# A change to a kernel

A Trainium2 kernel in raw Bass. Each change is traced through the code before it is run; then its result is given, and at the end why.

## The inputs

From the reference program:

~~~python
D_MODEL = 2048
BATCH = 1
SEQ = 256
DEPTH = 2
N_A_LAYERS = DEPTH // 2
N_B_LAYERS = DEPTH - N_A_LAYERS
GLA_HEADS = 4
GLA_QK_DIM = D_MODEL // 2
GLA_V_DIM = D_MODEL
GLA_DK = GLA_QK_DIM // GLA_HEADS
GLA_DV = GLA_V_DIM // GLA_HEADS
GLA_GATE_RANK = 16
GLA_GATE_TAU = 16.0
GLA_CHUNK = 64
GLA_IN_DIM = 2 * GLA_QK_DIM + 2 * GLA_V_DIM + GLA_GATE_RANK
SB_HEADS = 16
SB_HEAD_DIM = D_MODEL // SB_HEADS
SB_DIM = SB_HEADS * SB_HEAD_DIM
SB_Q_BLOCK = 128
D_FF = 4 * D_MODEL
N_MOD = 6
DEEPNORM_ALPHA = (2.0 * DEPTH) ** 0.25
DEEPNORM_BETA = (8.0 * DEPTH) ** -0.25
LN_EPS = 1e-5
RMS_EPS = 1e-5
kernel_name = "yoco_gla_stickbreaking_deepnorm_adaln"
_drawn_inputs = setup_inputs
def setup_inputs(seed: int = 0) -> dict:
    key = jax.random.key(seed)
    ks = jax.random.split(key, 24)
    def nrm(k, shape, std):
        return jax.random.normal(k, shape, jnp.float32) * std
    d = D_MODEL
    gla_col_scale = jnp.concatenate([
        jnp.ones((2 * GLA_QK_DIM,), jnp.float32),
        jnp.full((GLA_V_DIM,), DEEPNORM_BETA, jnp.float32),
        jnp.ones((GLA_V_DIM + GLA_GATE_RANK,), jnp.float32)])
    kv_col_scale = jnp.concatenate([
        jnp.ones((SB_DIM,), jnp.float32), jnp.full((SB_DIM,), DEEPNORM_BETA, jnp.float32)])
    return {
        "x": nrm(ks[0], (BATCH, SEQ, d), 1.0),
        "c": nrm(ks[1], (BATCH, d), 1.0),
        "ada_w": nrm(ks[2], (DEPTH, d, N_MOD * d), 0.1 * d ** -0.5),
        "ada_b": nrm(ks[3], (DEPTH, N_MOD * d), 0.01),
        "ln_g": 1.0 + nrm(ks[4], (DEPTH, 2, d), 0.02),
        "ln_b": nrm(ks[5], (DEPTH, 2, d), 0.02),
        "gla_w_in": nrm(ks[6], (N_A_LAYERS, d, GLA_IN_DIM), d ** -0.5) * gla_col_scale,
        "gla_w_gate_up": nrm(ks[7], (N_A_LAYERS, GLA_GATE_RANK, GLA_QK_DIM), GLA_GATE_RANK ** -0.5),
        "gla_b_gate": nrm(ks[8], (N_A_LAYERS, GLA_QK_DIM), 0.5),
        "gla_norm_g": 1.0 + nrm(ks[9], (N_A_LAYERS, GLA_DV), 0.02),
        "gla_w_out": nrm(ks[10], (N_A_LAYERS, GLA_V_DIM, d), DEEPNORM_BETA * GLA_V_DIM ** -0.5),
        "kv_ada_w": nrm(ks[11], (d, 2 * d), 0.1 * d ** -0.5),
        "kv_ada_b": nrm(ks[12], (2 * d,), 0.01),
        "w_kv": nrm(ks[13], (d, 2 * SB_DIM), d ** -0.5) * kv_col_scale,
        "sb_w_q": nrm(ks[14], (N_B_LAYERS, d, SB_DIM), d ** -0.5),
        "sb_w_out": nrm(ks[15], (N_B_LAYERS, SB_DIM, d), DEEPNORM_BETA * SB_DIM ** -0.5),
        "mlp_w1": nrm(ks[16], (DEPTH, d, D_FF), d ** -0.5),
        "mlp_b1": nrm(ks[17], (DEPTH, D_FF), 0.02),
        "mlp_w2": nrm(ks[18], (DEPTH, D_FF, d), DEEPNORM_BETA * D_FF ** -0.5),
        "mlp_b2": nrm(ks[19], (DEPTH, d), 0.02),
    }
def setup_inputs(seed=0):
    import zlib
    import numpy as np
    out = dict(_drawn_inputs(seed))
    spreads = {}
    factors = {'ada_b': 4.379,
     'gla_norm_g': 25.36,
     'kv_ada_w': 4.094,
     'kv_ada_b': 25.624,
     'mlp_b1': 4.353,
     'mlp_b2': 2.965}
    for name, (base, spread) in spreads.items():
        noise = np.random.default_rng([zlib.crc32(name.encode()), seed]).standard_normal(out[name].shape)
        drawn = base * np.exp(spread * noise) if base else spread * noise
        out[name] = __import__('jax').numpy.asarray(drawn.astype(out[name].dtype))
    for name, factor in factors.items():
        out[name] = (out[name] * factor).astype(out[name].dtype)
    return out
~~~

## The kernel

This version passes the check below. Parts that the changes do not touch are left out, as marked.

~~~python
import concourse.bass as bass
import numpy as np
from concourse import mybir
from collections import defaultdict
from contextlib import ExitStack
P = 128
D = 2048
SEQ = 256
TOK = SEQ // P
KT = D // P
FF = 4 * D
RANK = 16
TAU = 16.0
CHUNK = 64
# ... lines 15 to 19 left out
SB_H = 16
DH = D // SB_H
ALPHA = 4.0 ** 0.25
EPS = 1e-5
TW = 1024
SW = 512
# ... lines 26 to 60 left out
Z_AT = [T0["ak"] + 15 + 6 * p for p in range(SB_H // 2)]
HEAD_AT = [T0["av"] + 8 * (p // 2) + 12 + p % 2 for p in range(SB_H // 2)]
# ... lines 63 to 67 left out
def build_kernel(nc, tiles, mods, c_t, x_rows, mod_b, ln_t, b1_t, bg_t, w_gl, wgu, normg_t, ln_rows, b2_rows, out):
# ... lines 69 to 71 left out
    with ctx:
        def sb(name, shape, dt=F32):
            return ctx.enter_context(nc.sbuf_tensor(name, shape, dt))
        def sem(name):
            return ctx.enter_context(nc.semaphore(name))
        raw = sb("raw", [P, RING, TW])
        w_hi = sb("w_hi", [P, RING, TW], F32R)
        w_lo = sb("w_lo", [P, RING, TW], F32R)
        mod_w = sb("mod_w", [P, 2, D])
        cs = sb("cs", [P, D])
        X = sb("X", [P, TOK, D])
        h_hi = sb("h_hi", [P, KT, SEQ], F32R)
        h_lo = sb("h_lo", [P, KT, SEQ], F32R)
        R = sb("R", [P, 8 * D])
        G = sb("G", [P, D])
# ... lines 87 to 94 stand in the diff
        mod_t = sb("mod_t", [P, N_MODT])
        mod_bt = sb("mod_bt", [P, N_MODT])
        lnt = sb("lnt", [P, 4 * 2 * KT])
        b1t = sb("b1t", [P, 2 * FF // P])
        bgt = sb("bgt", [P, GJ])
        normg = sb("normg", [P, GLA_DV // P])
        coef = sb("coef", [P, 4, KT])
        coef2 = sb("coef2", [P, 4, KT])
        c_col = sb("c_col", [P, 2, KT])
        g_col = sb("g_col", [P, KT])
        stats = sb("stats", [P, TOK, 4, 6])
        mv = sb("mv", [P, TOK, 2])
        rstd = sb("rstd", [P, 8])
        ssq = sb("ssq", [P, 8])
        eps = sb("eps", [P, 1])
        ps = ctx.enter_context(nc.psum_tensor("ps", [P, 8, 512], F32))
# ... lines 111 to 116 left out
        SC = R[:, kk_at[NCH]:kk_at[NCH] + D].rearrange("p (h s t) -> p h s t", h=GLA_H, s=TOK)
# ... lines 118 to 120 left out
        glT = S[0:RANK, TW:TW + SEQ]
# ... lines 122 to 124 left out
        decay = sb("decay", [P, GJ, NCH])
        kT = R[:, 0:2 * D].rearrange("p (h t) -> p h t", h=SB_H)
        aV = R[:, 2 * D:4 * D].rearrange("p (a d) -> p a d", a=TOK)
        qT = R[:, 4 * D:6 * D].rearrange("p (h t) -> p h t", h=SB_H)
        ZW = SEQ + P
        wk = [[R[:, 6 * D + (2 * a + b) * 2 * ZW:6 * D + (2 * a + b + 1) * 2 * ZW].rearrange("p (h c) -> p h c", h=2)
# ... lines 131 to 135 left out
        raw_loaded = [sem(f"raw_loaded{i}") for i in range(RING)]
        mod_loaded = [sem(f"mod_loaded{i}") for i in range(2)]
        c_loaded, x_loaded, setup_loaded = sem("c_loaded"), sem("x_loaded"), sem("setup_loaded")
        ln_loaded, b2_loaded, out_stored = sem("ln_loaded"), sem("b2_loaded"), sem("out_stored")
        lead_loaded = [sem(f"lead_loaded{i}") for i in range(LEAD_BUFS)]
        consts_made, sc_cleared = sem("consts_made"), sem("sc_cleared")
        c_diag, c_spread, diag_made = sem("c_diag"), sem("c_spread"), sem("diag_made")
        mod_b_loaded, gl_loaded = sem("mod_b_loaded"), sem("gl_loaded")
        xt_copied, lead_coef, gl_done = sem("xt_copied"), sem("lead_coef"), sem("gl_done")
        hi_ready, lo_ready, tile_used, mod_done = sem("hi_ready"), sem("lo_ready"), sem("tile_used"), sem("mod_done")
        c_ln, c_log, c_sig, cs_ready = sem("c_ln"), sem("c_log"), sem("c_sig"), sem("cs_ready")
        coef_ready, xn_ready, x_updated = sem("coef_ready"), sem("xn_ready"), sem("x_updated")
        h_turned, h_full, h_hi_ready, h_lo_ready = (sem(n) for n in ("h_turned", "h_full", "h_hi_ready", "h_lo_ready"))
        rows_copied, blocks_turned = sem("rows_copied"), sem("blocks_turned")
        turned_act, turned_dve, squared = sem("turned_act"), sem("turned_dve"), sem("squared")
        src_hi, src_lo = sem("src_hi"), sem("src_lo")
        g_made, g_spread, g_copied = sem("g_made"), sem("g_spread"), sem("g_copied")
        var_ready, rstd_ready = sem("var_ready"), sem("rstd_ready")
        act_step, dve_step = sem("act_step"), sem("dve_step")
        gl_copied, gate_done, gate_sum = sem("gl_copied"), sem("gate_done"), sem("gate_sum")
        gate_ln, bc_ready, decay_ready = sem("gate_ln"), sem("bc_ready"), sem("decay_ready")
# ... lines 157 to 164 stand in the diff
            return {H_GLAO: 6 + pr % 2, H_KV: 4 + pr % 2}.get(occ, 4 + pr % 4)
        HALF_AT = {2 * i: i for i in range(HALF_BODY_MODS)}
        def mod_positions(per_body):
            return {j: i for i, j in enumerate(MOD_AT[per_body])}
        CONSTS, SETUP = 11, 80
        GATE_BANK = [4, 2, 4, 2]
        HALF_END = [[T0[n] + k * (h + 1) for h in range(2)] for n, k in (("go", 16), ("d0", 64), ("ao", 16), ("d1", 64))]
        LN_LOADS = [32, 64, 96, 128]
        @block.sync
        def _(sp):
# ... lines 175 to 213 left out
            for half in range(2):
                for tok in range(TOK):
                    cols = slice(half * TW, (half + 1) * TW)
                    sp.wait_ge(x_updated, 3 + TOK * half + tok + 1)
                    sp.dma_start(out[tok * P:(tok + 1) * P, cols], X[:, tok, cols]).then_inc(out_stored, 16)
            sp.wait_ge(out_stored, 16 * 2 * TOK)
        @block.gpsimd
        def _(pool):
            nc.gpsimd.memset(ident[:], 0.0).then_inc(diag_made, 1)
            nc.gpsimd.memset(ones[:], 1.0).then_inc(diag_made, 1)
            pool.wait_ge(diag_made, 2)
            nc.gpsimd.affine_select(out=ident[:], in_=ident[:], compare_op=ALU.not_equal, fill=1.0, base=0,
                                    pattern=[[-1, P]], channel_multiplier=1).then_inc(diag_made, 1)
# ... lines 227 to 246 stand in the diff
            nc.gpsimd.memset(SC, 0.0).then_inc(sc_cleared, 1)
            def load_rows(l):
                pool.dma_start(Bg[l], ln_rows[l, 0, :, :]).then_inc(ln_loaded, 16)
                pool.dma_start(Bb[l], ln_rows[l, 1, :, :]).then_inc(ln_loaded, 16)
            def load_b2(layer):
                pool.wait_ge(squared, 16 * (layer + 1))
                pool.dma_start(S[:], b2_rows[layer, :, :]).then_inc(b2_loaded, 16)
# ... lines 254 to 258 left out
            pool.wait_ge(a_exp, SB_H // 2)
# ... lines 260 to 264 left out
        def _(act):
            steps = [0]
            def link(ins):
                steps[0] += 1
                ins.then_inc(act_step, 1)
                act.wait_ge(act_step, steps[0])
# ... lines 271 to 288 left out
                def f():
                    act.wait_ge(tile_used, done)
                    if s is not None:
                        act.wait_ge(blocks_turned, s)
                    nc.scalar.activation(dst, ps[:, 2 * par:2 * par + 2, :], ACT.Copy).then_inc(rows_copied, 1)
# ... lines 294 to 296 left out
            def relu(s, i, layer, first=False):
                def f():
                    act.wait_ge(blocks_turned, s + 1)
                    if not (first and layer == 0):
                        act.wait_ge(squared, 16 * layer + i)
                    for blk in range(4):
                        col = 64 * layer + 4 * i + blk
                        ins = nc.scalar.activation(turned_buf[:, blk * SEQ:(blk + 1) * SEQ], ps[:, 6 + blk // 2, (blk % 2) * SEQ:(blk % 2 + 1) * SEQ],
                                                   ACT.Relu, bias=b1t[:, bass.ds(col, 1)])
                    ins.then_inc(turned_act, 1)
                return f
            def keep_turned(s, dst, scale=1.0):
                def f():
                    act.wait_ge(blocks_turned, s + 1)
                    nc.scalar.activation(dst, ps[:, 6:8, :].rearrange("p a n -> p (a n)"), ACT.Copy, scale=scale)\
                      .then_inc(turned_act, 1)
# ... lines 313 to 335 left out
                def f():
                    h_full_pair(occ, pr, co)
                    h_split_pair(occ, pr, used)
# ... lines 339 to 346 left out
            def gate_rows(occ, r):
                def f():
                    bank = GATE_BANK[occ]
                    if occ == 0:
                        act.wait_ge(blocks_turned, N_GLA_TURNED)
                    act.wait_ge(g_spread, 2 * occ + r + 1)
                    nc.scalar.activation(G[:, r * TW:(r + 1) * TW], ps[:, bank:bank + 2, :].rearrange("p a n -> p (a n)"), ACT.Copy)\
                      .then_inc(g_copied, 1)
                return f
            def norm_scale(occ, t=None):
                for tok in range(TOK):
# ... lines 358 to 361 left out
                    nc.scalar.activation(rstd[:, tok:tok + 1], rstd[:, tok:tok + 1], ACT.Exp, scale=-0.5).then_inc(rstd_ready, 1)
# ... lines 363 to 370 left out
            nc.scalar.activation(c_col[:, 1, :], c_col[:, 1, :], ACT.Exp).then_inc(c_sig, 1)
            act.wait_ge(c_spread, 1)
            nc.scalar.activation(cs[:], ps[:, 0:4, :].rearrange("p a n -> p (a n)"), ACT.Copy).then_inc(cs_ready, 1)
            act.wait_ge(consts_made, CONSTS)
# ... lines 375 to 389 left out
            def gl_out():
                act.wait_ge(gl_done, 1)
                nc.scalar.activation(glT, ps[0:RANK, 6, 0:SEQ], ACT.Copy).then_inc(gl_copied, 1)
# ... lines 393 to 402 left out
            def decays1():
                act.wait_ge(bc_ready, 1)
                nc.scalar.activation(flat(gEq), bc_f, ACT.Exp, scale=1.0 / TAU).then_inc(decay_ready, 1)
                nc.scalar.activation(decay[:], bc_f.rearrange("p (j n t) -> p j n t", j=GJ, t=CHUNK)[:, :, :, CHUNK - 1],
                                     ACT.Exp, scale=1.0 / TAU).then_inc(decay_ready, 1)
            def decays2():
                nc.scalar.activation(flat(gEki), bc_f, ACT.Exp, scale=-1.0 / TAU).then_inc(decay_ready, 1)
            def decays3():
                act.wait_ge(bc_ready, 2)
                nc.scalar.activation(flat(gEks), tmp_f, ACT.Exp, scale=1.0 / TAU).then_inc(decay_ready, 1)
            def v_out(i, dst, t):
                return rows_out(t + ST * (i + 1), i % 2, dst[:, :, i * SW:(i + 1) * SW])
            def scores_out():
                act.wait_ge(scores_done, 1)
                act.wait_ge(sc_cleared, 1)
                nc.scalar.activation(SC[:, :, 0, P:SEQ], ps[:, 4:8, P:SEQ], ACT.Copy).then_inc(scores_copied, 1)
            K, V, RR, O = T0["gq1"], T0["gv"], T0["gr"], T0["go"]
            rows3 = lambda v: v.rearrange("p (a n) -> p a n", a=TOK)
            for j, (bank, dst) in enumerate(((2, gla_rows[1]), (0, gla_rows[0]), (4, gla_rows[2]))):
                def f(j=j, bank=bank, dst=dst):
                    act.wait_ge(tile_used, K - LEAD_TILES + j + 1)
                    nc.scalar.activation(rows3(dst), ps[:, bank:bank + 2, :], ACT.Copy).then_inc(rows_copied, 1)
# ... lines 425 to 436 left out
                def f():
                    act.wait_ge(o_done, h + 1)
                    for tok in range(TOK):
                        link(nc.scalar.activation(o_junk, ps[:, 4 + tok, :], ACT.Square, accum_out=ssq[:, 2 * h + tok:2 * h + tok + 1]))
                return f
            def o_out(h):
                def f():
                    two = slice(2 * h, 2 * h + 2)
                    link(nc.scalar.activation(rstd[:, two], ssq[:, two], ACT.Ln, scale=1.0 / GLA_DV, bias=eps[:]))
                    link(nc.scalar.activation(rstd[:, two], rstd[:, two], ACT.Exp, scale=-0.5))
                    for tok in range(TOK):
                        ins = nc.scalar.activation(gO[:, tok, h * GLA_DV:(h + 1) * GLA_DV], ps[:, 4 + tok, :], ACT.Identity,
                                                   scale=rstd[:, 2 * h + tok:2 * h + tok + 1])
                    ins.then_inc(o_copied, 1)
                return f
            def r_abs(i):
                def f():
                    act.wait_ge(tile_used, RR + ST * (i + 1))
                    if i:
                        act.wait_ge(o_ready, i)
                    else:
                        act.wait_ge(blocks_turned, N_GLA_TURNED)
                    link(nc.scalar.activation(staged(), ps[:, 2 * (i % 2):2 * (i % 2) + 2, :], ACT.Abs))
                return f
            def r_exp(i):
                return lambda: link(nc.scalar.activation(rows_buf, rows_buf, ACT.Exp, scale=-1.0))
            def r_log1p(i):
                return lambda: nc.scalar.activation(rows_buf, rows_buf, ACT.Ln, bias=1.0).then_inc(r_ln, 1)
            def r_gate(i):
                def f():
                    act.wait_ge(r_log, i + 1)
                    nc.scalar.activation(rows_buf, rows_buf, ACT.Exp).then_inc(r_sig, 1)
# ... lines 469 to 481 left out
            def mlp(layer):
# ... lines 483 to 493 left out
                def split_src(kt, slot, m, made):
                    def f():
                        act.wait_ge(tile_used, m)
                        act.wait_ge(squared, 16 * layer + made)
                        nc.scalar.activation(h_hi[:, slot:slot + 2, :], R[:, bass.ds(kt * SEQ, 2 * SEQ)].rearrange("p (a t) -> p a t", a=2),
                                             ACT.Copy).then_inc(src_hi, 1)
# ... lines 500 to 515 left out
            for i in range(8):
                t = Q + 8 * i
                dst, scale = (qT, DH ** -0.5) if i < 4 else (kT, 1.0)
# ... lines 519 to 522 left out
            for pr in range(PAIRS):
                H[Q + 27 + pr].append(h_pair(H_KV, pr, co=coef, used=Q + 24 + pr + 1))
            for i in range(4):
                H[V + 8 * i + 10].append(v_out(i, aV, V))
            def z_part(p):
                def f():
                    if p < 2:
# ... lines 530 to 544 stand in the diff
                    act.wait_ge(head_done, p + 1)
                    nc.scalar.activation(qT[:, 2 * p:2 * p + 2, :], ps[:, 6 + p % 2, :].rearrange("p (a t) -> p a t", a=2), ACT.Copy)\
                      .then_inc(head_kept, 1)
                return f
            def o_split(p):
                def f():
                    act.wait_ge(head_kept, p + 1)
                    act.wait_ge(tile_used, V + 24 + p + 1)
                    nc.scalar.activation(h_hi[:, 2 * p:2 * p + 2, :], qT[:, 2 * p:2 * p + 2, :], ACT.Copy).then_inc(head_hi, 1)
# ... lines 554 to 560 stand in the diff
            for i in range(1, 8):
                body(Q + BODY * i)
            norm_scale(2, T0["u1"])
            mlp(1)
        @block.vector
        def _(dve):
            steps = [0]
            def link(ins):
                steps[0] += 1
                ins.then_inc(dve_step, 1)
                dve.wait_ge(dve_step, steps[0])
            def split_tile(t, slot, first=False):
# ... lines 573 to 575 left out
                nc.vector.tensor_tensor(w_lo[:, slot, :], raw[:, slot, :], w_hi[:, slot, :].bitcast(F32), ALU.subtract)\
                  .then_inc(lo_ready, 1)
            def mod_tile(a, buf, loaded, lap):
                dve.wait_ge(loaded, 16 * lap)
                nc.vector.scalar_tensor_tensor(buf, buf, 1.0, cs[:], ALU.mult, ALU.mult,
# ... lines 581 to 598 left out
            def make_coef(co, scale, shift, ln):
                sc, sh = MOD[scale], MOD[shift]
                dve.wait_ge(mod_done, max(sc, sh) + KT)
                link(nc.vector.tensor_tensor(co[:, 2, :], mod_t[:, sc:sc + KT], mod_bt[:, sc:sc + KT], ALU.add))
                link(nc.vector.tensor_tensor(co[:, 1, :], mod_t[:, sh:sh + KT], mod_bt[:, sh:sh + KT], ALU.add))
                g, b = lnt[:, 2 * ln * KT:(2 * ln + 1) * KT], lnt[:, (2 * ln + 1) * KT:(2 * ln + 2) * KT]
                link(nc.vector.scalar_tensor_tensor(co[:, 3, :], co[:, 2, :], 1.0, b, ALU.add, ALU.mult))
                link(nc.vector.tensor_tensor(co[:, 1, :], co[:, 1, :], co[:, 3, :], ALU.add))
                nc.vector.scalar_tensor_tensor(co[:, 0, :], co[:, 2, :], 1.0, g, ALU.add, ALU.mult).then_inc(coef_ready, 1)
            def h_pair(occ, pr):
                dve.wait_ge(h_hi_ready, PAIRS * occ + pr + 1)
                full = turned_buf[:, (pr % 2) * 512:(pr % 2 + 1) * 512]
                nc.vector.tensor_tensor(h_lo[:, 2 * pr:2 * pr + 2, :], full.rearrange("p (a t) -> p a t", a=2),
                                        h_hi[:, 2 * pr:2 * pr + 2, :].bitcast(F32), ALU.subtract).then_inc(h_lo_ready, 1)
# ... lines 613 to 615 left out
            def gate_column(occ, name):
                g = MOD[name]
                dve.wait_ge(mod_done, g + KT)
                nc.vector.scalar_tensor_tensor(g_col[:], mod_t[:, g:g + KT], 1.0, mod_bt[:, g:g + KT], ALU.add, ALU.add).then_inc(g_made, 1)
            def residual(occ, half, tok, alpha, ns=(0, 1)):
                bank = {(0, 0): 0, (0, 1): 4, (1, 0): 2, (1, 1): 6}[half, tok] + ns[0]
                at, width = half * TW + ns[0] * SW, len(ns) * SW
                cols = slice(at, at + width)
# ... lines 624 to 660 left out
            def update_piece(l, q, mult):
                tok, cols = q // 2, slice((q % 2) * TW, (q % 2 + 1) * TW)
                def f():
                    if q == 0 and mult:
                        dve.wait_ge(ln_loaded, LN_LOADS[l])
                        dve.wait_ge(h_turned, PAIRS * {0: H_M0, 1: H_KV, 2: H_M1}[l] + PAIRS)
                        dve.wait_ge(xn_ready, 4 * (l + 1))
                    row = (Bg if mult else Bb)[l][:, cols]
                    ins = nc.vector.tensor_tensor(X[:, tok, cols], X[:, tok, cols], row, ALU.mult if mult else ALU.add)
                    if q == 3 and not mult:
                        ins.then_inc(x_updated, 1)
                    else:
                        link(ins)
# ... lines 674 to 681 left out
            nc.vector.scalar_tensor_tensor(c_col[:, 1, :], c_col[:, 0, :], 0.0, c_col[:, 1, :], ALU.min, ALU.subtract).then_inc(c_log, 1)
# ... lines 683 to 685 left out
            nc.vector.tensor_tensor(S[:].rearrange("p (j n) -> p j n", n=P), ident[:].unsqueeze(1).to_broadcast([P, KT, P]),
                                    c_col[:, 0, :].unsqueeze(2).to_broadcast([P, KT, P]), ALU.mult).then_inc(c_diag, 1)
# ... lines 688 to 691 left out
            def lead_h(pr):
                dve.wait_ge(h_hi_ready, pr + 1)
                nc.vector.tensor_tensor(h_lo[:, 2 * pr:2 * pr + 2, :], xT[:, 2 * pr:2 * pr + 2, :],
                                        h_hi[:, 2 * pr:2 * pr + 2, :].bitcast(F32), ALU.subtract).then_inc(h_lo_ready, 1)
            def lead_tile(t):
                split_tile(t, t % RING, first=t < RING)
            for pr in range(PAIRS + 1):
# ... lines 699 to 705 left out
                if pr < PAIRS:
# ... lines 707 to 709 left out
                    nc.vector.tensor_tensor(coef[:, 1, kts], mod_t[:, a + 2:a + 4], mod_bt[:, a + 2:a + 4], ALU.add).then_inc(lead_coef, 1)
            g3 = lambda v: v.rearrange("p (j t) -> p j t", j=GJ)
            chunks = lambda v: v.rearrange("p (c t) -> p c t", t=CHUNK)
            def gate_logits():
                dve.wait_ge(gate_done, 1)
                dve.wait_ge(setup_loaded, SETUP)
                nc.vector.tensor_tensor(g3(bc_f), ps[:, 4:8, :].rearrange("p a (b t) -> p (a b) t", b=2),
                                        bgt[:].unsqueeze(2).to_broadcast([P, GJ, SEQ]), ALU.add).then_inc(gate_sum, 1)
# ... lines 718 to 721 left out
            def running_sums():
                nc.vector.tensor_tensor_scan(bc_f, reset_f, tmp_f, 0.0, ALU.mult, ALU.add).then_inc(bc_ready, 1)
            def sums_to_end():
                dve.wait_ge(bc_ready, 1)
                nc.vector.tensor_tensor(chunks(tmp_f), chunks(bc_f)[:, :, CHUNK - 1:CHUNK].to_broadcast([P, GJ * NCH, CHUNK]),
                                        chunks(bc_f), ALU.subtract).then_inc(bc_ready, 1)
            def gla_keys(i):
                def f():
                    dve.wait_ge(blocks_turned, i + 1)
                    dve.wait_ge(decay_ready, 4)
                    turned = ps[:, 6:8, :].rearrange("p a (b t) -> p (a b) t", b=2)
                    js = slice(4 * i, 4 * i + 4)
                    for n in range(NCH):
                        c = slice(n * CHUNK, (n + 1) * CHUNK)
                        ins = nc.vector.tensor_tensor(KK[n][:, js, c], turned[:, :, c], gEki[:, js, c], ALU.mult)
                        if n + 1 < NCH:
                            ins = nc.vector.tensor_tensor(KK[n + 1][:, js, c], turned[:, :, c], gEks[:, js, c], ALU.mult)
                    ins.then_inc(turned_dve, 1)
# ... lines 740 to 747 left out
                def f():
                    dve.wait_ge(blocks_turned, 2 + i + 1)
                    turned = ps[:, 6:8, :].rearrange("p a n -> p (a n)")
                    js = slice(4 * i, 4 * i + 4)
                    nc.vector.scalar_tensor_tensor(gqd[:, js, :].rearrange("p j t -> p (j t)"), turned, GLA_DK ** -0.5,
                                                   gEq[:, js, :].rearrange("p j t -> p (j t)"), ALU.mult, ALU.mult)\
                      .then_inc(turned_dve, 1)
                return f
            def scores_masked_out():
                dve.wait_ge(scores_copied, 1)
                for st in range(TOK):
# ... lines 759 to 762 left out
                    ins = nc.vector.tensor_tensor(SC[:, :, st, st * P + CHUNK:(st + 1) * P], ps[:, 4:8, hi],
# ... lines 764 to 772 left out
            def r_logit(i):
                def f():
                    rows = rows_buf.rearrange("p (a n) -> p a n", a=TOK)
                    dve.wait_ge(r_ln, i + 1)
                    nc.vector.scalar_tensor_tensor(rows, r_rows(i), 0.0, rows, ALU.min, ALU.subtract).then_inc(r_log, 1)
                return f
            def r_times_sig(i):
                def f():
                    rows = rows_buf.rearrange("p (a n) -> p a n", a=TOK)
                    dve.wait_ge(r_sig, i + 1)
                    nc.vector.tensor_tensor(rows, r_rows(i), rows, ALU.mult).then_inc(r_taken, 1)
                return f
            def o_gate(i):
                def f():
                    o = gO[:, :, i * SW:(i + 1) * SW]
                    dve.wait_ge(r_taken, i + 1)
                    dve.wait_ge(o_copied, i + 1)
                    nc.vector.tensor_tensor(o, o, rows_buf.rearrange("p (a n) -> p a n", a=TOK), ALU.mult).then_inc(o_ready, 1)
# ... lines 791 to 805 left out
            def mlp(layer):
                up, down, s, l = T0[f"u{layer}"], T0[f"d{layer}"], TURNED0[f"u{layer}"], 2 * layer
                def square(i):
                    def f():
                        dve.wait_ge(turned_act, s - N_GLA_TURNED + i + 1)
                        nc.vector.tensor_tensor(R[:, bass.ds(i * TW, TW)], turned_buf, turned_buf, ALU.mult).then_inc(squared, 1)
# ... lines 812 to 823 left out
                def split_src(kt, slot, m, made):
                    def f():
                        dve.wait_ge(src_hi, m)
                        dve.wait_ge(squared, 16 * layer + made)
                        nc.vector.tensor_tensor(h_lo[:, slot:slot + 2, :], R[:, bass.ds(kt * SEQ, 2 * SEQ)].rearrange("p (a t) -> p a t", a=2),
                                                h_hi[:, slot:slot + 2, :].bitcast(F32), ALU.subtract).then_inc(src_lo, 1)
                    return f
                def bias_rows():
# ... lines 832 to 834 left out
                    link(nc.vector.tensor_tensor(S[:], S[:], G[:], ALU.mult))
                def add_bias(tok):
                    return lambda: link(nc.vector.scalar_tensor_tensor(X[:, tok, :], X[:, tok, :], ALPHA, S[:], ALU.mult, ALU.add))
# ... lines 838 to 853 left out
            h_start(H_Q, Q)
            H[Q + 17].append(lambda: gate_column(2, "g_a1"))
            for pr in range(PAIRS):
                H[Q + 28 + pr].append(lambda pr=pr: h_pair(H_KV, pr))
            update_hooks(1, K + 5)
            def z_part(p):
                def f():
# ... lines 861 to 876 stand in the diff
                    dve.wait_ge(head_hi, p + 1)
                    nc.vector.tensor_tensor(h_lo[:, 2 * p:2 * p + 2, :], qT[:, 2 * p:2 * p + 2, :],
                                            h_hi[:, 2 * p:2 * p + 2, :].bitcast(F32), ALU.subtract).then_inc(head_lo, 1)
# ... lines 880 to 886 stand in the diff
            run(Q, skip=PRE)
            for i in range(1, 8):
                run(Q + BODY * i)
            make_coef(coef, "sc_m1", "sh_m1", 2)
            normalise(2, ALPHA, T0["u1"], H_M1)
            mlp(1)
            last_parts(3, 1.0)
            dve.wait_ge(ln_loaded, LN_LOADS[3])
            for half in range(2):
                cols = slice(half * TW, (half + 1) * TW)
                for tok in range(TOK):
                    x = X[:, tok, cols]
                    dve.wait_ge(var_ready, 6 + tok + 1)
                    link(nc.vector.scalar_tensor_tensor(x, x, mv[:, tok, 0:1], Bg[3][:, cols], ALU.subtract, ALU.mult))
                    dve.wait_ge(rstd_ready, 6 + tok + 1)
                    nc.vector.scalar_tensor_tensor(x, x, rstd[:, tok:tok + 1], Bb[3][:, cols], ALU.mult, ALU.add).then_inc(x_updated, 1)
        @block.tensor
        def _(pe):
            mm = nc.tensor.matmul
            def times_hi(dst, kt, tok, slot, c, start, more=False):
                toks = slice(tok * P, (tok + 1) * P)
                mm(dst, h_hi[:, kt, toks], w_hi[:, slot, c], start=start, stop=False, skip_group_check=more)
                return mm(dst, h_lo[:, kt, toks], w_hi[:, slot, c], start=False, stop=False, skip_group_check=more)
            def times_lo(dst, kt, tok, slot, c, stop, more=False):
                return mm(dst, h_hi[:, kt, tok * P:(tok + 1) * P], w_lo[:, slot, c], start=False, stop=stop, skip_group_check=more)
            def stripe_tile(t, j, par, inputs=None, slot=None, bank=None):
# ... lines 913 to 916 left out
                bank = 2 * par if bank is None else bank
                parts = [(2 * (j % ST) + i, tok, slice(i * SW, (i + 1) * SW)) for i in range(2) for tok in range(TOK)]
                for kt, tok, c in parts:
                    times_hi(ps[:, bank + tok, :], kt, tok, slot, c, kt == 0, more=True)
                pe.wait_ge(lo_ready, t + 1)
                for kt, tok, c in parts:
                    last = times_lo(ps[:, bank + tok, :], kt, tok, slot, c, kt == KT - 1, more=True)
                last.then_inc(tile_used, 1)
# ... lines 925 to 932 left out
            def turn(u, s, freed, rows=rows_buf):
                def f():
                    pe.wait_ge(rows_copied, u + 1)
                    for sm, v in freed:
                        pe.wait_ge(sm, v)
                    for blk in range(4):
                        for tok in range(TOK):
                            o = (blk % 2) * SEQ + tok * P
                            last = nc.tensor.transpose(ps[:, 6 + blk // 2, o:o + P],
                                                       rows[:, tok * SW + blk * P:tok * SW + (blk + 1) * P], ident[:])
                    last.then_inc(blocks_turned, 1)
                return f
            def turn_pair(occ, pr, src, bufs=4):
# ... lines 946 to 949 left out
                for i in range(2):
                    kt = 2 * pr + i
                    for tok in range(TOK):
                        last = nc.tensor.transpose(ps[:, h_bank(occ, pr), i * SEQ + tok * P:i * SEQ + (tok + 1) * P],
                                                   src[:, tok, kt * P:(kt + 1) * P], ident[:])
                last.then_inc(h_turned, 1)
            def turn_normed(occ, pr, l):
                def f():
                    pe.wait_ge(xn_ready, 4 * l + pr // 2 + 1)
                    turn_pair(occ, pr, X)
# ... lines 960 to 964 left out
            def gate_spread(occ, r):
                def f():
                    pe.wait_ge(g_made, occ + 1)
                    if r:
                        pe.wait_ge(g_copied, 2 * occ + 1)
                    for i in range(8):
                        kt = 8 * r + i
                        last = nc.tensor.transpose(ps[:, GATE_BANK[occ] + i // 4, (i % 4) * P:(i % 4 + 1) * P],
                                                   g_col[:, kt:kt + 1].to_broadcast([P, P]), ident[:])
                    last.then_inc(g_spread, 1)
# ... lines 975 to 1002 left out
            for n in range(4):
                last = mm(ps[:, n, :], ones[:], S[:, n * SW:(n + 1) * SW], start=True, stop=True)
            last.then_inc(c_spread, 1)
            pe.wait_ge(x_loaded, 16)
            pe.wait_ge(consts_made, CONSTS)
# ... lines 1008 to 1011 left out
            for pr in range(PAIRS):
                pe.wait_ge(h_lo_ready, pr + 1)
                for kt in (2 * pr, 2 * pr + 1):
                    c = slice(kt * RANK, (kt + 1) * RANK)
                    last = mm(ps[0:RANK, 6, 0:SEQ], gl_w[:, c], xT[:, kt, :], start=kt == 0, stop=kt == KT - 1)
                if pr == PAIRS - 1:
                    last.then_inc(gl_done, 1)
# ... lines 1019 to 1021 left out
            def gates():
# ... lines 1023 to 1025 left out
                for j in range(GJ):
                    last = mm(ps[:, 4 + j // 2, (j % 2) * SEQ:(j % 2 + 1) * SEQ], wgu_f[:, j * P:(j + 1) * P], glT, start=True, stop=True)
                last.then_inc(gate_done, 1)
            def scores():
                pe.wait_ge(turned_dve, 4)
                for h in range(GLA_H):
                    for n in range(NCH):
                        for st in range(n // 2 + 1):
                            m = min(P, CHUNK * (n + 1) - st * P)
                            for j in (2 * h, 2 * h + 1):
                                last = mm(ps[0:m, 4 + h, st * SEQ + n * CHUNK:st * SEQ + (n + 1) * CHUNK],
                                          KK[n][:, j, st * P:st * P + m], gqd[:, j, n * CHUNK:(n + 1) * CHUNK],
                                          start=j % 2 == 0, stop=j % 2 == 1)
                last.then_inc(scores_done, 1)
            def o_head(h):
                def f():
                    if h == 0:
                        pe.wait_ge(scores_copied, 1)
                        pe.wait_ge(scores_masked, 1)
                        pe.wait_ge(rows_copied, STRIPE0["gv"] + 4)
                    else:
                        pe.wait_ge(o_copied, h)
                        pe.wait_ge(g_copied, min(h, 2))
                    for tok in range(TOK):
                        for st in range(tok + 1):
                            last = mm(ps[:, 4 + tok, :], SC[:, h, st, tok * P:(tok + 1) * P],
                                      gV[:, st, h * GLA_DV:(h + 1) * GLA_DV], start=st == 0, stop=st == tok)
                    last.then_inc(o_done, 1)
                return f
            def gate_spread_after(occ, r, sm, v):
                def f():
                    pe.wait_ge(sm, v)
                    gate_spread(occ, r)()
                return f
            def turn_o(pr):
                def f():
                    pe.wait_ge(o_ready, pr // 2 + 1)
                    turn_pair(H_GLAO, pr, gO, bufs=2)
# ... lines 1064 to 1097 left out
            wide(O + 16, 1, True, narrow, last=True)
            def mlp(layer):
# ... lines 1100 to 1111 left out
                for half in range(2):
# ... lines 1113 to 1125 left out
                    if half == 1:
                        wide(t + 3 * BODY, half, False, src(3), {}, last=True)
# ... lines 1128 to 1137 left out
                def f():
                    if pr == 0:
                        pe.wait_ge(g_copied, 6)
                    turn_pair(H_KV, pr, X, bufs=2)
                return f
            for pr in range(PAIRS):
                H[Q + 24 + pr].append(turn_kv(pr))
            def z_part(p):
# ... lines 1146 to 1170 stand in the diff
                    pe.wait_ge(a_exp, p + 1)
                    pe.wait_ge(rows_copied, STRIPE0["av"] + p // 2 + 1)
                    pe.wait_ge(turned_act, TURNED0["ak"] + 4 - N_GLA_TURNED)
                    if p >= 2:
                        pe.wait_ge(head_kept, p - 1)
                    for i in range(2):
                        h = 2 * p + i
                        c = slice(h * DH, (h + 1) * DH)
                        mm(ps[:, 6 + p % 2, i * SEQ:(i + 1) * SEQ], aV[:, 0, c], qT[:, h, :], start=True, stop=False)
                        last = mm(ps[:, 6 + p % 2, i * SEQ + P:(i + 1) * SEQ], aV[:, 1, c], kT[:, h, 0:P], start=False, stop=True)
                    last.then_inc(head_done, 1)
# ... lines 1182 to 1194 stand in the diff
            wide(O + 16, 1, True, heads, last=True)
            mlp(1)
def _stripes(w):
    n = w.shape[1] // SW
    return w.reshape(ST, 2, P, n, SW).transpose(3, 0, 2, 1, 4).reshape(n * ST, P, TW)
def _halves(w):
    k = w.shape[0] // P
# ... lines 1202 to 1237 left out
def kernel(**inputs):
# ... lines 1239 to 1246 left out
    args.append(nc.dram_tensor("out", (SEQ, D), mybir.dt.float32, kind="ExternalOutput").ap())
    build_kernel(nc, *args)
    r = _run(nc, [arrays], core_ids=[0])
    return r.results[0]["out"].reshape(1, SEQ, D)
~~~

## The check

Each version is built for the chip and then run in the instruction-level simulator with its race detector on. The run must end, and the outputs must be finite and agree with the reference within bounds. A version can fail by a data race, a semaphore race, a deadlock, NaN or inf, wrong values, a read of memory that it has not written, or a refusal by the build. The simulator fills memory that was never written with NaN and refuses most reads of bytes that still belong to an earlier tile.

## Change 1, to the kernel above

~~~diff
--- before.py
+++ after.py
@@ -87,8 +87,7 @@
         S = sb("S", [P, D])
         ident = sb("ident", [P, P])
         ones = sb("ones", [P, P])
-        neg_ones = sb("neg_ones", [P, P])
-        neg_later = sb("neg_later", [P, P])
+        keep_sum = sb("keep_sum", [P, 2 * (SEQ + P)], BF16)
         incl = sb("incl", [P, P])
         mask_bf = sb("mask_bf", [P, P], BF16)
         ident_bf = sb("ident_bf", [P, P], BF16)
@@ -157,8 +156,8 @@
         scores_done, scores_copied, scores_masked = sem("scores_done"), sem("scores_copied"), sem("scores_masked")
         r_ln, r_log, r_sig, part_done = sem("r_ln"), sem("r_log"), sem("r_sig"), sem("part_done")
         o_done, o_copied, r_taken, o_ready = sem("o_done"), sem("o_copied"), sem("r_taken"), sem("o_ready")
-        z_done, z_ln, sp_ready, later_done, logit_ready, a_exp, head_done, head_kept, head_hi, head_lo = (
-            sem(n) for n in ("z_done", "z_ln", "sp_ready", "later_done", "logit_ready", "a_exp",
+        z_done, z_ln, sp_ready, logit_ready, a_turned, a_exp, head_done, head_kept, head_hi, head_lo = (
+            sem(n) for n in ("z_done", "z_ln", "sp_ready", "logit_ready", "a_turned", "a_exp",
                              "head_done", "head_kept", "head_hi", "head_lo"))
         block = ctx.enter_context(nc.Block())
         def h_bank(occ, pr):
@@ -227,20 +226,20 @@
             for dst, src in ((lnt, ln_t), (b1t, b1_t), (bgt, bg_t), (normg, normg_t)):
                 pool.dma_start(dst[:], src).then_inc(setup_loaded, 16)
             pool.dma_start(wgu_f, wgu).then_inc(setup_loaded, 16)
-            nc.gpsimd.memset(neg_ones[:], -1.0).then_inc(consts_made, 1)
-            nc.gpsimd.memset(neg_later[:], -1.0).then_inc(consts_made, 1)
+            nc.gpsimd.memset(keep_sum[:], 1.0).then_inc(consts_made, 1)
             nc.gpsimd.memset(incl[:], 1.0).then_inc(consts_made, 1)
             nc.gpsimd.memset(mask_bf[:], -1e30).then_inc(consts_made, 1)
             nc.gpsimd.memset(eps[:], EPS).then_inc(consts_made, 1)
             nc.gpsimd.memset(reset_f, 1.0).then_inc(consts_made, 1)
-            pool.wait_ge(consts_made, 6)
+            pool.wait_ge(consts_made, 5)
             nc.gpsimd.memset(reset_f.rearrange("p (c t) -> p c t", t=CHUNK)[:, :, 0:1], 0.0).then_inc(consts_made, 1)
-            nc.gpsimd.affine_select(out=neg_later[:], in_=neg_later[:], compare_op=ALU.is_ge, fill=0.0, base=-1,
-                                    pattern=[[-1, P]], channel_multiplier=1).then_inc(consts_made, 1)
+            row_ends = keep_sum[:].rearrange("p (h c) -> p h c", h=2)
+            nc.gpsimd.memset(row_ends[:, :, P - 1:P], 0.0).then_inc(consts_made, 1)
+            nc.gpsimd.memset(row_ends[:, :, ZW - 1:ZW], 0.0).then_inc(consts_made, 1)
             nc.gpsimd.affine_select(out=incl[:], in_=incl[:], compare_op=ALU.is_ge, fill=0.0, base=0,
                                     pattern=[[1, P]], channel_multiplier=-1).then_inc(consts_made, 1)
             nc.gpsimd.affine_select(out=mask_bf[:], in_=mask_bf[:], compare_op=ALU.is_ge, fill=0.0, base=0,
-                                    pattern=[[-1, P]], channel_multiplier=1).then_inc(consts_made, 1)
+                                    pattern=[[1, P]], channel_multiplier=-1).then_inc(consts_made, 1)
             pool.wait_ge(consts_made, 10)
             nc.gpsimd.tensor_copy(ident_bf[:], ident[:]).then_inc(consts_made, 1)
             pool.wait_ge(mod_done, LEAD)
@@ -530,15 +529,14 @@
                         act.wait_ge(x_updated, 2)
                     act.wait_ge(z_done, p + 1)
                     if p >= 2:
-                        act.wait_ge(a_exp, p - 1)
+                        act.wait_ge(logit_ready, p - 1)
                     ln_of_exp(wk[p % 2][0], ps[:, 4:6, 0:ZW], z_ln)
                 return f
             def a_part(p):
                 def f():
-                    act.wait_ge(logit_ready, p + 1)
-                    w1 = wk[p % 2][0]
-                    nc.scalar.activation(qT[:, 2 * p:2 * p + 2, :], w1[:, :, 0:SEQ], ACT.Exp)
-                    nc.scalar.activation(kT[:, 2 * p:2 * p + 2, 0:P], w1[:, :, SEQ:ZW], ACT.Exp).then_inc(a_exp, 1)
+                    act.wait_ge(a_turned, p + 1)
+                    nc.scalar.activation(qT[:, 2 * p:2 * p + 2, :], ps[:, 4:6, 0:SEQ], ACT.Exp)
+                    nc.scalar.activation(kT[:, 2 * p:2 * p + 2, 0:P], ps[:, 4:6, SEQ:ZW], ACT.Exp).then_inc(a_exp, 1)
                 return f
             def o_part(p):
                 def f():
@@ -554,7 +552,7 @@
                 return f
             for p in range(SB_H // 2):
                 H[Z_AT[p] + 3].append(z_part(p))
-                H[Z_AT[p] + 7].append(a_part(p))
+                H[Z_AT[p] + 8].append(a_part(p))
                 H[HEAD_AT[p] + 3].append(o_part(p))
                 H[HEAD_SPLIT_AT[p]].append(o_split(p))
             body(Q, skip=PRE)
@@ -861,16 +859,16 @@
                     z, w1, w2 = ps[:, 4:6, 0:ZW], wk[p % 2][0], wk[p % 2][1]
                     dve.wait_ge(z_ln, p + 1)
                     if p >= 2:
-                        dve.wait_ge(sp_ready, p)
-                    nc.vector.scalar_tensor_tensor(w2, z, 0.0, w1, ALU.max, ALU.add)
-                    nc.vector.scalar_tensor_tensor(w1, z, 0.0, w1, ALU.min, ALU.subtract).then_inc(sp_ready, 1)
+                        dve.wait_ge(a_turned, p - 1)
+                    nc.vector.scalar_tensor_tensor(w2, z, 0.0, w1, ALU.max, ALU.add).then_inc(sp_ready, 1)
+                    dve.wait_ge(sp_ready, p + 1)
+                    sums, terms = (w.rearrange("p h c -> p (h c)")[:, ::-1] for w in (w1, w2))
+                    link(nc.vector.tensor_tensor_scan(sums, keep_sum[:, ::-1], terms, 0.0, ALU.mult, ALU.add))
                 return f
             def a_part(p):
                 def f():
-                    w1 = wk[p % 2][0]
-                    dve.wait_ge(sp_ready, p + 1)
-                    dve.wait_ge(later_done, p + 1)
-                    nc.vector.tensor_tensor(w1, w1, ps[:, 4:6, 0:ZW], ALU.add).then_inc(logit_ready, 1)
+                    w1, w2 = wk[p % 2]
+                    nc.vector.tensor_tensor(w2, ps[:, 4:6, 0:ZW], w1, ALU.subtract).then_inc(logit_ready, 1)
                 return f
             def o_split(p):
                 def f():
@@ -880,7 +878,7 @@
                 return f
             for p in range(SB_H // 2):
                 H[Z_AT[p] + 4].append(z_part(p))
-                H[Z_AT[p] + 6].append(a_part(p))
+                H[Z_AT[p] + 5].append(a_part(p))
                 H[HEAD_SPLIT_AT[p] + 1].append(o_split(p))
             for j, f in half0(2, ALPHA).items():
                 H[O + 16 + j] += f
@@ -1146,25 +1144,23 @@
                 def f():
                     pe.wait_ge(turned_act, TURNED0["ak"] + p // 2 + 1 - N_GLA_TURNED)
                     if p:
-                        pe.wait_ge(logit_ready, p)
+                        pe.wait_ge(a_exp, p)
                     for i in range(2):
                         h, bank = 2 * p + i, ps[:, 4 + i, :]
-                        mm(bank[:, 0:SEQ], kT[:, h, 0:P], qT[:, h, :], start=True, stop=False)
+                        mm(bank[:, 0:P], qT[:, h, 0:P], kT[:, h, 0:P], start=True, stop=False)
                         mm(bank[:, 0:P], ident_bf[:], mask_bf[:], start=False, stop=True)
-                        mm(bank[:, SEQ:ZW], kT[:, h, P:SEQ], qT[:, h, P:SEQ], start=True, stop=False)
+                        mm(bank[:, P:ZW], qT[:, h, P:SEQ], kT[:, h, :], start=True, stop=False)
                         last = mm(bank[:, SEQ:ZW], ident_bf[:], mask_bf[:], start=False, stop=True)
                     last.then_inc(z_done, 1)
                 return f
-            def later_part(p):
-                def f():
-                    w2 = wk[p % 2][1]
-                    pe.wait_ge(sp_ready, p + 1)
+            def turn_logits(p):
+                def f():
+                    pe.wait_ge(logit_ready, p + 1)
                     for i in range(2):
-                        o = ps[:, 4 + i, :]
-                        mm(o[:, 0:SEQ], neg_later[:], w2[:, i, 0:SEQ], start=True, stop=False)
-                        mm(o[:, P:SEQ], neg_ones[:], w2[:, i, SEQ:ZW], start=False, stop=True)
-                        last = mm(o[:, SEQ:ZW], neg_later[:], w2[:, i, SEQ:ZW], start=True, stop=True)
-                    last.then_inc(later_done, 1)
+                        for blk in range(3):
+                            cols = slice(blk * P, (blk + 1) * P)
+                            last = nc.tensor.transpose(ps[:, 4 + i, cols], wk[p % 2][1][:, i, cols], ident[:])
+                    last.then_inc(a_turned, 1)
                 return f
             def head_part(p):
                 def f():
@@ -1182,13 +1178,13 @@
                 return f
             for p in range(SB_H // 2):
                 H[Z_AT[p]].append(z_part(p))
-                H[Z_AT[p] + 3].append(later_part(p))
+                H[Z_AT[p] + 4].append(turn_logits(p))
                 H[HEAD_AT[p]].append(head_part(p))
             for i in range(6):
                 stripes(Q + BODY * i, u + 2 * i, {0: H_Q, 2: H_KV}.get(i))
             heads = lambda j: (head_lo, j // 2 + 1)
             pe.wait_ge(rows_copied, STRIPE0["av"] + 3)
-            pe.wait_ge(logit_ready, SB_H // 2)
+            pe.wait_ge(a_exp, SB_H // 2)
             wide(O, 0, True, heads)
             pe.wait_ge(rows_copied, STRIPE0["av"] + 4)
             pe.wait_ge(head_kept, SB_H // 2)
~~~

### Trace

1. Hunks in order.
- SBUF: `neg_ones` and `neg_later` (512 B each) go; `keep_sum` [128, 768] BF16 (1536 B) comes.
- Semaphores: `later_done` goes, `a_turned` comes.
- Pool: constant memsets, `pool.wait_ge(consts_made, 5)`, two column memsets, `mask_bf` with its sign flipped.
- ACT: `z_part` waits `logit_ready`; `a_part` reads PSUM banks 4:6 after `a_turned`, hook +8.
- DVE: softplus into w2, a reversed scan into w1, a subtract into w2, hook +5.
- PE: `z_part` has q stationary and k moving; `turn_logits` at +4 replaces `later_part`; the wait before `wide(O, 0...)` becomes `a_exp`.

2. Space. Growth is 512 B. The printed large tensors are `mod_w`, `cs`, `X`, `h_hi`, `h_lo`, `R`, `G`, `S`: 16384+8192+16384+16384+16384+65536+8192+8192 = 155648 B. `RING` is in left-out lines. At RING=4, 49152 B more gives 204800. Small ones: constants 3584, mod tables about 1792 for 14 mods, `lnt`/`b1t`/`bgt`/`normg` 1072, coefs 512, the rest near 600, so about 212360 B against about 212,800 usable. It fits by some 400 B if no further tensor is hidden in left-out lines; RING=5 was impossible already. This stays a small risk.

3. Constants count. First batch: `keep_sum`, `incl`, `mask_bf`, `eps`, `reset_f` = 5, matching the wait of 5. Then the reset columns, two `row_ends` memsets, `incl`, `mask_bf` = 10, matching `pool.wait_ge(consts_made, 10)`. The copy makes 11 = `CONSTS`. The edits follow the full memset through the semaphore.

4. Who orders `keep_sum` for DVE? ACT executes `act.wait_ge(consts_made, CONSTS)` before its hooks, then increments `z_ln`; DVE waits `z_ln` p+1 before the scan. The order is transitive.

5. Scores. `mm(bank[:, 0:P], qT[:, h, 0:P], kT[:, h, 0:P])` gives rows t 0..127, columns s 0..127. `bank[:, P:ZW]` gives rows t 128..255 with s 0..255, so keys 128..255 lie in columns 256..383 = `SEQ:ZW`. Both diagonal blocks receive the mask. The new select keeps -1e30 where c-p>=0, that is key >= query; the old one kept it where p-c>=0 with p the key. Same strict mask.
The second `start=True` clears the bank's bits, as the Trainium skill's PSUM page says, but block 0 is already complete; the mask matmul then finds bits set by `P:ZW` and adds. Width 384 fp32 is 1536 B, inside one bank.

6. Does the scan reset where needed? Flat order is reversed from column 767. Zeros sit at 127 and 383 of each head (flat 767, 511, 383, 127). Reversed, 767 starts head 1's second block, 511 its first block, 383 and 127 do the same for head 0. Each block gets an inclusive suffix sum. With w2 = max(z,0)+ln(1+exp(-|z|)) = softplus, z minus that sum equals log-sigmoid(z) minus the later softplus terms, which is the old logit. Masked terms have softplus 0 and logit -1e30, so exp gives 0. No inf arises. The values 0 and 1 are exact in bf16, and DVE computes in fp32.

7. Operand legality. The scan has bf16 and fp32 SBUF inputs starting at partition 0, output fp32 SBUF. Steps of -1 are hardware access steps; slicing `[:, ::-1]` depends on the builder, which is not printed. The regions merged by rearrange come from one contiguous 2*ZW slice. The subtract has one PSUM input, which is allowed. Transposes are fp32 in, fp32 identity, fp32 PSUM.

8. DVE hazards. The first STT writes w2 and reads w1; `dve.wait_ge(sp_ready, p + 1)` makes that complete before the scan overwrites w1. `link` waits for the scan before `a_part` reads w1 and rewrites w2. Both same-engine hazards have semaphores.

9. Double buffers, p=0, 2, 7. At p=0 no reuse wait. At p=2, ACT waits `logit_ready` 1, so the subtract of pair 0 has read w1; DVE waits `a_turned` 1, so PE has read pair 0's w2. At p=7 the values are 6 and 6, covering pair 5. Buffers are safe.

10. Banks 4 and 5. PE writes z, ACT reads it before `z_ln`, DVE reads twice before `logit_ready`, PE transposes after that, ACT reads after `a_turned`, and the next z waits `a_exp` p. Every change of hands is ordered. ACT's second Exp carries `a_exp` and the first precedes it on the FIFO queue; the passing form used that same pair.

11. Transposed layout. Blocks 0 and 1 land as [s0, t 0..255], copied to `qT`; block 2 as [s1, t 128..255], copied to `kT[:, h, 0:P]`. `head_part` uses `aV[:, 0]` with `qT` and `aV[:, 1]` with `kT` into `P:SEQ`. Orientation matches. Overwritten q and k belong to the same pair, read by z before `z_done`.

12. Can the hooks deadlock? PE at Z+4 needs DVE hook +5; previously +3 needed +4, the same lead. PE at Z_AT[p+1] = Z+6 now needs ACT hook Z+8, a lead of two tiles. With a ring of 4, ACT's split of tile t+2 needs only tile t-2 used. ACT's own order has `a_part(p)` at +8 before `z_part(p+1)` at +9. Known hooks in that window: `v_out` at V+8i+10 needs V+8(i+1) tiles, at most t; `o_part` follows its head by 3. The k-stripe `turn` and `keep_turned` hooks are left out; a keep at ak+29 fed by a turn at ak+28 would block, and the page does not settle it. The wait on `turned_act` at ak+15 shows stripe 0 is kept around there, making residues of 6 or 7 likely, outside ak+27..29.

13. End of loop. The last `a_part` is at ak+65; if av follows ak by 32 tiles, that is O+1. PE waits `a_exp` 8 before O, so ACT must reach two tiles into O, again within the ring. `v_out(3)` at O+2 comes later and is not needed by that wait. Pool's `a_exp` 8 wait now implies all reads of w1 and w2 are finished.

14. Weighing. No fault follows from printed lines. Riskiest access is the transpose over banks 4:6, closed by `pe.wait_ge(logit_ready, p + 1)`. Residual risks are the unseen hook spacing (deadlock), the tight space and the reversed slices. The forecast is a pass.

Verdict before the run: it passes the check (chance of passing: 80 in 100).

### Result

The version passed the check. It also gave the right result on a Trainium2 chip.

## Why change 1 passed

A near version failed with a data race:

~~~text
PsumBankConflict: PSUM bank conflict (core 0): PE WRITE(ps) and the earlier Activation READ(ps) both use PSUM bank 4, partitions 0-31, and nothing orders them: the earlier instruction is Activation instruction #900 and engine PE is only synchronized with Activation instructions through #895.
Prior Instruction I-4190 : ACT Activation out=[dt.float32@R_set+3584:[[16384, 128], [256, 2], [1, 128]]] in=[dt.float32@ps_set+2304:[[4096, 128], [512, 2], [1, 128]], 0, 1, 0] func=ActivationFunctionType.Exp  update:S[a_exp]++1
[cut]
~~~

From that version to this one:

~~~diff
--- before.py
+++ after.py
@@ -1185,5 +1185,5 @@
             heads = lambda j: (head_lo, j // 2 + 1)
             pe.wait_ge(rows_copied, STRIPE0["av"] + 3)
-            pe.wait_ge(logit_ready, SB_H // 2)
+            pe.wait_ge(a_exp, SB_H // 2)
             wide(O, 0, True, heads)
             pe.wait_ge(rows_copied, STRIPE0["av"] + 4)
~~~

The easiest place to break was the hand-over of PSUM banks 4 and 5 after the last pair. Before the change, the last reader of those banks was DVE's add, which incremented `logit_ready`, so `pe.wait_ge(logit_ready, SB_H // 2)` before `wide(O, 0, True, heads)` was enough. After it, `turn_logits` writes the banks again and ACT's `a_part` reads `ps[:, 4:6, 0:SEQ]` and `ps[:, 4:6, SEQ:ZW]`; only the second Exp increments `a_exp`.

The near version kept the `logit_ready` wait. Its message names PE's write against ACT instruction #900, an Exp reading 128 columns per bank and updating `a_exp`: the `SEQ:ZW` read, with PE synchronized only through #895. The PE write is not named; it is likely the first `wide` matmul reaching bank 4. `pe.wait_ge(a_exp, SB_H // 2)` waits for all eight pairs and closes it. Between pairs, `pe.wait_ge(a_exp, p)` in PE's `z_part` does the same.

The PSUM page supplies the rule: TensorE writing while ScalarE reads one bank and quadrant raises `PSUM_COLLISION`, so semaphores must guard by bank. The near version on a chip: not run. The passing version ran correctly on one.

The trace in hindsight. The forecast was right. Step 10 lists the bank hand-overs and closes them within the loop with "the next z waits `a_exp` p"; it does not carry them to the consumer after the last pair. Step 13 notes the wait for `a_exp` 8 before O, but tests it only for deadlock and never says it protects banks 4 and 5. Step 2 (`RING`, hidden tensors), step 12 (left-out `turn` and `keep_turned` hooks) and step 13's 32-tile spacing rested on unseen lines or a guess. The pass settles that this build fits, accepts the reversed slices and does not deadlock.

To carry over. When a change adds a later PSUM reader on another engine, make every wait that frees that bank for a write after the new read cover the new reader (here by its own semaphore), including the one after the loop's last trip.
